# A change to a kernel

A Trainium2 kernel in raw Bass. Each change is traced through the code before it is run; then its result is given, and at the end why.

## The inputs

From the reference program:

~~~python
D_MODEL = 2048
BATCH = 1
SEQ = 256
DEPTH = 1
N_DN_HEADS = 8
DN_HEAD_DIM = 128
DN_WIDTH = N_DN_HEADS * DN_HEAD_DIM
N_FOURIER_GROUPS = 8
FOURIER_GROUP_DIM = 128
FOURIER_WIDTH = N_FOURIER_GROUPS * FOURIER_GROUP_DIM
CONV_WIDTH = 5
CHUNK = 64
D_FF = 4 * D_MODEL
N_BRANCHES = 2
EPS = 1e-6
SPLIT_SIZES = (DN_WIDTH, DN_WIDTH, DN_WIDTH, DN_WIDTH, FOURIER_WIDTH, 4 * N_DN_HEADS, N_BRANCHES * D_MODEL)
IN_WIDTH = int(sum(SPLIT_SIZES))
SPLIT_POINTS = tuple(int(s) for s in np.cumsum(SPLIT_SIZES)[:-1])
N_MEM = 256
BRANCH_W = 1024
N_BRANCH = 3
CHUNK_2 = 128
SG_GROUPS = 8
SG_GROUP_W = BRANCH_W // SG_GROUPS
SSM_GROUP_W = 16
SSM_GROUPS = BRANCH_W // SSM_GROUP_W
SSM_STATE = 64
XA_HEADS = 4
XA_HEAD_DIM = BRANCH_W // XA_HEADS
N_IN = 7 * BRANCH_W + N_BRANCH * D_MODEL
DT_MIN = 1e-3
DT_MAX = 1e-1
EIG_CLIP = 1e-4
_drawn_inputs = setup_inputs
def setup_inputs(seed=0):
    out = dict(first_inputs(seed))
    for name, value in second_inputs(seed + 1).items():
        if name != "x":
            out[name + "_2"] = value
    return out
def setup_inputs(seed=0):
    import zlib
    import numpy as np
    out = dict(_drawn_inputs(seed))
    spreads = {}
    factors = {'g_mix': 3.306,
     'g_dn_head': 6.559,
     'mem_norm_g_2': 8.0,
     'sg_ln_g_2': 30.955,
     'sg_ln_b_2': 200.0,
     'ssm_a_re_2': 64.0,
     'ssm_a_im_2': 24.024,
     'ssm_log_dt_2': 27.656,
     'ssm_b_re_2': 33.912,
     'ssm_b_im_2': 34.272,
     'ssm_c_re_2': 32.52,
     'ssm_c_im_2': 34.688,
     'glu_w_2': 25.193,
     'glu_b_2': 200.0,
     'g_mlp': 8.0,
     'sg_b_2': 5.139,
     'ssm_d_2': 3.3}
    for name, (base, spread) in spreads.items():
        noise = np.random.default_rng([zlib.crc32(name.encode()), seed]).standard_normal(out[name].shape)
        drawn = base * np.exp(spread * noise) if base else spread * noise
        out[name] = __import__('jax').numpy.asarray(drawn.astype(out[name].dtype))
    for name, factor in factors.items():
        out[name] = (out[name] * factor).astype(out[name].dtype)
    return out
~~~

## The kernel

This version passes the check below. Parts that the changes do not touch are left out, as marked.

~~~python
from contextlib import ExitStack
import numpy as np
import concourse.bass as bass
from concourse import mybir
F32 = mybir.dt.float32
F32R = mybir.dt.float32r
ALU = mybir.AluOpType
ACT = mybir.ActivationFunctionType
AX = mybir.AxisListType
P = 128
T = 256
NT = T // P
D = 2048
KD = D // P
W = 1024
KW = W // P
HD = 128
NW = 512
KU = 4
# ... lines 20 to 61 left out
CHUNKS = weight_chunks()
# ... lines 63 to 70 left out
def end(name, n):
    return FIRST[INDEX[(name, n)] + 1]
# ... lines 73 to 121 left out
def schedule():
    s = {}
    put_at = lambda place, *step: s.setdefault(place, []).append(step)
    put = lambda slot, *step: put_at(2 * slot + 1, *step)
    f = end("w_f", 1)
    for part in range(4):
# ... lines 128 to 142 left out
        at = end("w_v", half)
# ... lines 144 to 147 left out
    put(end("w_gate_a", 3) - 1, "load_z")
    for k in range(8):
        put(end("w_gate_a", 3) + 1 if k < 2 else end("w_fourier" if k < 6 else "w_dn_up", (k - 2) % 4) + 1,
            "load_gate", k)
    at = 2 * end("w_gate_a", 3) - 1
    for part, place in enumerate((0, 2, 4, 6)):
# ... lines 154 to 156 left out
    put(end("w_dn_up", 0), "load_x")
    for n in range(4):
        if n:
# ... lines 160 to 166 stand in the diff
            for part in range(4):
                put_at(at + 1 + part, "turn_rows", "mlp", n, part, 4)
            put_at(at + 5, "turn_gain", "mlp", n)
# ... lines 170 to 172 left out
        at = 2 * end(f"w_mlp_down{NPIECE - 1}", 0) + 3 + 8 * n
        for part in range(8):
            put_at(at + part, "turn_rows", "pre", n, part, 2)
# ... lines 176 to 187 stand in the diff
            put_at(2 * e + 9 + part, "mem_turn", t, part)
        for n in range(4):
            put_at(2 * e + 10 + 4 * n, "mem_stats", t, n)
# ... lines 191 to 193 left out
        put(e + 12, "mem_root", t)
    put(end("w_mlp_up", 3) + 20, "load_mem", 1)
    put(end("w_o", 3) + 1, "mlp_root")
# ... lines 197 to 205 left out
    put(a + 1, "final_root")
    for k in range(4):
        put(a + 11 + k, "final_scale", k)
# ... lines 209 to 216 stand in the diff
    a = end("w2_bx", 1) + 1
    put(a - 1, "load_u")
    put(a, "load_b")
    put(a, "ssm_u")
    for i in range(17):
        for part, place in enumerate((0, 2, 3, 5)):
            put_at(2 * (a + 3) + 1 + SSM_PLACES * i + place, "ssm", i, part)
    a += 3 + -(-SSM_PLACES * 17 // 2)
    for i, name in enumerate(("load_av", "load_ln_gb", "load_au", "load_ag")):
        put(a - 1 + i, name)
    put(a + 4, "load_km")
    for part in range(3):
        put_at(2 * a + 4 + 2 * part, "sg_norm", part)
# ... lines 230 to 241 stand in the diff
        put(a + 4 + 3 * h, "xa_score", h)
        put(a + 5 + 3 * h, "xa_prob", h)
        put(a + 6 + 3 * h, "xa_out", h)
    assert a + 16 < end("w2_gate2", 3)
    put(a + 16, "load_xg")
    for k in range(12):
        j, n = (0, 2, 1)[(k - 2) // 4], (k - 2) % 4
        put(end("w2_gate2", 3) + 1 if k < 2 else end(f"w_branch{j}", n) + 1, "load_gate2", k)
    put(end("glu_w", 1), "load_bg")
    put(end("w_branch1", 0), "load_post_g")
    put(end("w2_gate2", 3) - 3, "xa_gate")
    put(end("glu_w", 1), "glu_rest")
    put(end("glu_w", 1) + 2, "glu_gate")
    at = 2 * end("w2_gate2", 3) + 1
    for part in range(16):
        put_at(at + part, "turn_plain", "xo", part)
    put_at(at + 17, "plain_hi", "xo")
    put_at(at + 19, "plain_lo", "xo")
    at = 2 * end("w_branch0", 3) - 1
    for part in range(8):
# ... lines 262 to 270 left out
    def done(self, *names):
        self.count += 1
        for n in names:
            self.new[n] = (self.key, self.count)
        return 1
    def engine_of(self, name):
        return self.old[name][0] if self.old else "act"
    def at(self, *names):
        marks = [self.old[n] if self.old else ("act", 1) for n in names]
        assert len({key for key, _ in marks}) == 1, names
        return max(value for _, value in marks)
# ... lines 282 to 284 left out
KB = 1024
def build(nc, t_in, out, old, new):
    with ExitStack() as ctx:
        sem = lambda n: ctx.enter_context(nc.semaphore(n))
# ... lines 289 to 291 left out
        def at(name, off, shape, dt=F32):
            return nc.alloc_sbuf_tensor_at(name, shape, dt, offset=base + off)
# ... lines 294 to 305 left out
        b_hi, b_lo = [], []
# ... lines 307 to 309 left out
        b_raw = [at(f"b{i}_raw", bb + (16 * i + 8) * KB, [P, KW, T]) for i in range(2)]
# ... lines 311 to 357 left out
        y_rows = region("y_rows", 0, [P, NT, D])
# ... lines 359 to 381 left out
        av = region("av", 0, [P, NT, W])
# ... lines 383 to 386 left out
        km_rows = region("km_rows", 40, [P, NT, W])
        kmT = region("kmT", 0, [P, KW, T])
        vm = region("vm", 40, [P, NT, W])
        xq_rows = region("xq_rows", 8, [P, NT, W])
        xqT = region("xqT", 32, [P, KW, T])
# ... lines 392 to 395 left out
        glu = region("glu", 40, [P, NT, W])
        bg_rows = region("bg_rows", 48, [P, NT, W])
        acc = ctx.enter_context(nc.psum_tensor("acc", [P, 2, NT, NW], F32))
        banks = ctx.enter_context(nc.psum_tensor("banks", [P, 4, NW], F32))
        spilled = nc.dram_tensor("spilled", [len(SPILLS), NT, P, NW], F32).ap()
        act_done, dve_done, pool_done, pe_done = (sem(f"{e}_done") for e in ("act", "dve", "pool", "pe"))
        done = {"act": act_done, "dve": dve_done, "pool": pool_done, "pe": pe_done}
# ... lines 403 to 406 left out
        pe_used = sem("pe_used")
# ... lines 408 to 410 left out
        loaded = {n: sem(f"loaded_{n}") for n in (
            "x_0", "x_1", "x_2", "x_3", "small", "rest", "w_sc", "level", "dft", "z", "gate0", "gate1", "x2", "mem", "g_final", "c",
            "u", "b_in", "av", "au", "ag", "ln_gb", "w_sg", "km", "vm", "xq", "xg",
            "glu_b", "bg", "post_g")}
# ... lines 415 to 450 left out
        def wide_jobs(rows, dst, mode, gains=None, ts_=range(NT), kts=KD):
            return [(rows_src(rows, t, kt), dst(kt, t), mode, gains and wide(gains[:, kt:kt + 4], P))
# ... lines 453 to 456 left out
        A_FREE = {"heads": end("w_gate_a", 3), "mlp": end("w_dn_up", 3), "pre": end("w_mlp_up", 2 * NPIECE - 1)}
        JOBS = {
# ... lines 459 to 462 left out
            "y": wide_jobs(y_rows, b_dst, "plain"),
            "mlp": wide_jobs(x_rows, a_dst, "gain", cols["g_mlp"]),
            "merge": wide_jobs(y_rows, b_dst, "plain"),
        }
        mem_piece = lambda t, n: [x[:, 4 * n:4 * n + 4, t * P:(t + 1) * P] for x in (m_raw, m_hi, m_lo)]
        a_piece = lambda t, n: [x[:, 4 * n:4 * n + 4, t * P:(t + 1) * P] for x in (a_raw, a_hi, a_lo)]
        TURN_GAIN = {"mlp": cols["g_mlp"], "pre": pre_gain}
# ... lines 470 to 475 stand in the diff
            if name in ("w_o", "w_out"):
                return lambda k: (b_hi[k // KW][:, k % KW, :], b_lo[k // KW][:, k % KW, :])
            if name in ("w_fourier", "w_branch0"):
                return lambda k: (b_hi[0][:, k, :], b_lo[0][:, k, :])
            if name in ("glu_w",):
                return lambda k: (b_hi[1][:, k, :], b_lo[1][:, k, :])
            if name.startswith("w_mlp_down"):
                i = int(name[10:]) % 2
                return lambda k: (b_hi[i][:, k, :], b_lo[i][:, k, :])
            if name.startswith("xa_w"):
                return lambda k: (m_hi[:, k, :], m_lo[:, k, :])
            first = KW if name == "w_branch1" else 0
            return lambda k: (a_hi[:, first + k, :], a_lo[:, first + k, :])
# ... lines 489 to 504 left out
        def _(sp):
            me = Side("sp", sp, done, old, new)
            def weight(n):
                if n >= RAW:
                    sp.wait_ge(pe_used, n - RAW + 1)
                sp.dma_start(raw[:, n % RAW, :], t_in["w"][n]).then_inc(landed[n % RAW], 16)
            def load(dst, src, landing):
                sp.dma_start(dst, src).then_inc(landing, 16)
            def load_spilled(dst, matrix, n, landing):
                for t in range(NT):
                    k = (NT * SPILL_OF[INDEX[(matrix, n)]] + t) % RAW
                    sp.wait_ge(spill_stored[k], spills_until(matrix, n, t))
                sp.dma_start(dst, spill(matrix, n)).then_inc(landing, 16)
# ... lines 518 to 520 left out
            def load_z():
                sp.wait_ge(pe_done, me.at("scan1.3.out.PE"))
                sp.wait_ge(dve_done, me.at("scan1.3.out.DVE"))
                load_rows(z_rows[:, :, :, :].rearrange("p t h c -> p t (h c)"), "w_z", loaded["z"])
            def load_gate(k):
                m = "w_gate_f" if k < 4 else "w_gate_a"
                if k < 2:
                    for n in (2, 3):
                        for t in range(NT):
                            sp.wait_ge(spill_stored[(2 * n + t) % RAW], spills_until("w_gate_a", n, t))
                elif k < 6:
                    sp.wait_ge(dve_emptied, emptied(INDEX[("w_fourier", k - 2)], "dve"))
                else:
                    sp.wait_ge(dve_done, me.at(f"w_dn_up{k - 6}.y"))
                load_spilled(gate_in[:, k % 2], m, k % 4, loaded[f"gate{k % 2}"])
            def load_x():
                sp.wait_ge(act_done, me.at("heads.hi"))
                sp.wait_ge(dve_done, me.at("heads.lo"))
                load(x_rows[:, :, :], t_in["x"].rearrange("t p n -> p t n"), loaded["x2"])
# ... lines 540 to 545 stand in the diff
                load(mem_rows[:, :], t_in["mem"][t], loaded["mem"])
            def load_g_final():
                sp.wait_ge(pe_used, end(f"w_mlp_down{NPIECE - 2}", 3))
                load(gain[:, :], t_in["g_final"], loaded["g_final"])
            def load_c():
                sp.wait_ge(dve_done, me.at("pre.T"))
                load(c_in[:, 0], t_in["c_re"], loaded["c"])
                load(c_in[:, 1], t_in["c_im"], loaded["c"])
            def load_u():
                sp.wait_ge(dve_done, me.at("pre.T"))
                load_rows(u_rows, "w2_bx", loaded["u"])
            def load_b():
                for t in range(NT):
                    sp.wait_ge(spill_stored[2 + t], spills_until("xa_wk", 1, t))
                load(b_in[:, :, :, :], t_in["b_in"], loaded["b_in"])
            def load_av():
                sp.wait_ge(pe_done, me.at("ssm16.y"))
                sp.wait_ge(dve_done, me.at("ssm15.DVE"))
                sp.wait_ge(pool_done, me.at("ssm15.POOL"))
                load_rows(av, "w2_av", loaded["av"])
                load(w_sg[:, :, :], t_in["w_sg"], loaded["w_sg"])
# ... lines 567 to 573 stand in the diff
                load_rows(xq_rows, "w2_xq", loaded["xq"])
            def load_xg():
                sp.wait_ge(act_done, me.at("xa3.out"))
                sp.wait_ge(pe_done, me.at("xa3.score"))
                load_rows(xg_rows, "w2_xg", loaded["xg"])
                load(glu_b[:, :], t_in["glu_b"], loaded["glu_b"])
            def load_gate2(k):
                j, n = (0, 2, 1)[k // 4], k % 4
                if k < 2:
                    for c in (2, 3):
                        for t in range(NT):
                            sp.wait_ge(spill_stored[(2 * c + t) % RAW], spills_until("w2_gate2", c, t))
                elif k < 6:
                    sp.wait_ge(dve_emptied, emptied(INDEX[("w_branch0", k - 2)], "dve"))
                else:
                    sp.wait_ge(dve_done, me.at(f"w_branch{(0, 2, 1)[(k - 2) // 4]}{(k - 2) % 4}.y"))
                load_spilled(gate_in[:, k % 2], f"w2_gate{j}", n, loaded[f"gate{k % 2}"])
            def load_bg():
                sp.wait_ge(pe_done, me.at("gelu_rows.T"))
                load_rows(bg_rows, "w2_bg", loaded["bg"])
            def load_post_g():
                sp.wait_ge(dve_done, me.at("glu.T"))
                load(post_gain[:, :], t_in["post_g"], loaded["post_g"])
            def store(i):
                k = SPILL_OF[i]
                for t in range(NT):
                    sp.wait_ge(act_emptied, emptied(i, "act") - NT + t + 1)
                    b = (NT * k + t) % RAW
                    src = stage_b if CHUNKS[i][0].startswith("xa_w") else stage
                    sp.dma_start(spilled[k, t], src[:, b, :]).then_inc(spill_stored[b], 16)
# ... lines 604 to 636 left out
            for t, n0, n1 in FINAL_DVE:
                sp.wait_ge(dve_done, me.at(f"out{t}{n0}"))
                sp.dma_start(out[0, t * P:(t + 1) * P, n0 * NW:n1 * NW], y_rows[:, t, n0 * NW:n1 * NW])\
                    .then_inc(out_stored, 16)
            sp.wait_ge(out_stored, 16 * len(FINAL_DVE))
        @block.scalar
        def _(act):
# ... lines 644 to 646 left out
            def split(n):
                act.wait_ge(landed[n % RAW], 16 * (n // RAW + (n % RAW > 0)))
                if n >= HIGH:
                    act.wait_ge(pe_used, n - HIGH + 1)
                act.activation(w_hi[:, n % HIGH, :], raw[:, n % RAW, :], ACT.Copy)\
                   .then_inc(hi_split, 1)
            def quarter(n, k):
                c = slice(k * NW, (k + 1) * NW)
                act.wait_ge(landed[n] if n else quarter_landed[k], 16)
                act.activation(w_hi[:, n, c], raw[:, n, c], ACT.Copy).then_inc(early_hi, 1)
            def job(tag, j):
                src, dst, mode, g = JOBS[tag][j]
# ... lines 659 to 676 left out
            def mem_hi(t, n):
                turned_rows, hi, _ = mem_piece(t, n)
                act.wait_ge(dve_done, me.at(f"mem{t}.{n}.gain"))
                act.activation(hi, turned_rows, ACT.Copy).then_inc(act_done, me.done(f"mem{t}.{n}.hi", f"mem{t}.hi"))
            def turn_hi(tag, n):
                act.wait_ge(pe_used, A_FREE[tag])
# ... lines 683 to 687 left out
            def rows_in(tag, n):
                if tag in A_FREE:
                    act.wait_ge(pe_used, A_FREE[tag])
# ... lines 691 to 699 left out
            def heads_in(j):
                act.wait_ge(pe_used, A_FREE["heads"])
# ... lines 702 to 706 left out
            def empty(i):
# ... lines 708 to 710 left out
                act.wait_ge(pe_used, FIRST[i + 1])
# ... lines 712 to 719 left out
                for t in range(NT):
                    src, func = acc[:, i % 2, t, :], ACT.Copy
# ... lines 722 to 728 left out
                    elif name == "w_mlp_up":
                        dst, func = hidden[:, t, (n % 2) * NW:(n % 2 + 1) * NW], ACT.Relu
# ... lines 731 to 737 left out
                    act.activation(dst, src, func, scale=rms(norm, t)).then_inc(act_emptied, 1)
            def tables():
                act.wait_ge(loaded["rest"], 16)
                act.wait_ge(loaded["w_sc"], 16)
# ... lines 742 to 747 stand in the diff
                for q, t in halves():
                    at = (slice(None), slice(4 * q, 4 * q + 4), slice(t * P, (t + 1) * P))
                    act.activation(hi[at], raw_rows[at], ACT.Copy).then_inc(act_done, me.done(f"{tag}.hi"))
            def scalars(part):
                if part == 0:
                    act.wait_ge(pe_done, me.at("scT.proj"))
                    act.activation(scT[0:32, :], bank_of("scT", 0)[0:32, 0:T], ACT.Copy)\
# ... lines 755 to 810 left out
            def conv_back(half, x):
                for t in range(NT):
                    act.wait_ge(pe_done, me.at(f"v{half}.T{t}"))
                    for c in range(2):
                        rs = slice(64 * c, 64 * c + 64)
                        act.activation(v_mix[rs, (t + c) % 2], four(bank_of(f"v{half}", t)[rs, :]), ACT.Copy)\
                            .then_inc(act_done, me.done(f"v{half}.rows{t}"))
# ... lines 818 to 838 left out
            def ssm_small(part):
                T_ = lambda i: ssm_t[:, i, :]
                if part == 0:
                    act.wait_ge(pe_used, end(f"w_mlp_down{NPIECE - 1}", 3))
# ... lines 843 to 849 left out
            def ssm_u():
                for j in range(4):
                    t, q = j // 2, j % 2
                    act.wait_ge(pe_done, me.at(f"uT.{j}.T"))
                    act.activation(uT[:, 4 * q:4 * q + 4, t * P:(t + 1) * P], four(bank_of("uT", j)), ACT.Copy)\
# ... lines 855 to 861 left out
            def gelu_turn():
                act.wait_ge(act_done, me.here())
                act.wait_ge(pe_done, me.at("sg_mix.PE"))
# ... lines 865 to 872 stand in the diff
                    act.activation(dst[:, 4 * q:4 * q + 4, t * P:(t + 1) * P], four(bank_of(tag, j)), ACT.Copy,
                        scale=scale)\
                        .then_inc(act_done, me.done(f"{tag}.{j}.t"))
            def xa_score(h):
# ... lines 877 to 883 left out
            def xa_prob(h):
                act.wait_ge(pe_done, me.at(f"xa{h}.PT"))
                act.activation(flat(probT[:, :, :]), bank_of("xp", h), ACT.Copy)\
                    .then_inc(act_done, me.done(f"xa{h}.pT"))
            def xa_out(h):
                act.wait_ge(pe_done, me.at(f"xa{h}.O"))
                act.activation(flat(xqT[:, 2 * h:2 * h + 2, :]), bank_of("xo_", h), ACT.Copy)\
                    .then_inc(act_done, me.done(f"xa{h}.out"))
            def glu_rest():
                act.wait_ge(dve_emptied, emptied(INDEX[("glu_w", 1)], "dve"))
                act.activation(flat(glu[:, :, :]), flat(glu[:, :, :]), ACT.Sigmoid)\
                    .then_inc(act_done, me.done("glu.sig"))
            steps = {"tables": tables, "scalars": scalars, "decays": decays, "fourier": fourier, "conv_in": conv_in, "conv_silu": conv_silu, "conv_root": conv_root,
# ... lines 897 to 899 left out
                     "x_in": lambda n: rows_in("x", n), "y_in": lambda n: rows_in("y", n),
                     "mlp_in": lambda n: rows_in("mlp", n) if n == 3 else None,
                     "merge_in": lambda n: rows_in("merge", n), "mem_hi": mem_hi, "turn_hi": turn_hi,
                     "x_root": lambda: root("x", RMS["x"], NT), "mlp_root": lambda: root("mlp", RMS["mlp"], NT),
                     "mem_root": lambda t: root(f"mem{t}", RMS["mem"] + t, 1),
                     "final_root": lambda: root("final", RMS["final"], NT),
                     "pre_root": lambda: root("pre", RMS["pre"], NT),
# ... lines 907 to 914 stand in the diff
            def slot_work(n):
                run_steps(me, steps, 2 * n)
                if n + AHEAD < UNITS:
# ... lines 918 to 927 left out
        def _(pool):
# ... lines 929 to 1027 left out
            def ssm_small(part):
# ... lines 1029 to 1031 left out
                pool.wait_ge(dve_done, me.at("pre.lo"))
                pool.wait_ge(pe_used, end("xa_wk", 1))
# ... lines 1034 to 1044 left out
        def _(dve):
# ... lines 1046 to 1048 left out
            def split(n):
                dve.wait_ge(hi_split, n + 1 - EARLY)
                dve.tensor_tensor(w_lo[:, n % RAW, :], raw[:, n % RAW, :], w_hi[:, n % HIGH, :].bitcast(F32),
                                  ALU.subtract).then_inc(lo_split, 1)
# ... lines 1053 to 1057 left out
            def job(tag, j, part=None):
                src, dst, mode, g = JOBS[tag][j]
                if mode == "plain":
                    dve.wait_ge(act_done, me.at(f"{tag}.{j}.hi"))
                    dve.tensor_tensor(dst[1], four(bank_of(tag, j)), dst[0].bitcast(F32), ALU.subtract)\
                        .then_inc(dve_done, me.done(f"{tag}.{j}.lo", f"{tag}.lo"))
# ... lines 1064 to 1069 left out
                if mode == "gain" and part != "lo":
                    if ts_user[k]:
                        dve.wait_ge(act_done, me.at(f"{ts_user[k]}.hi"))
                        if part == "tmp":
                            dve.wait_ge(dve_done, me.at(f"{ts_user[k]}.lo"))
# ... lines 1075 to 1082 left out
                dve.tensor_tensor(dst[1], four(ts[:, k, :]), dst[0].bitcast(F32), ALU.subtract)\
                    .then_inc(dve_done, me.done(f"{tag}.{j}.lo", f"{tag}.lo"))
                ts_user[k] = f"{tag}.{j}"
            def turn_strips(rows, raw_rows, first, count, done_as):
                for o in range(first, first + count):
                    strip, d = o // 4, o % 4
                    at, to = slice(32 * strip, 32 * strip + 32), slice(32 * d, 32 * d + 32)
                    src = rows[at].rearrange("p t (k d i) -> p d t k i", d=4, i=32)[:, d]
                    dst = raw_rows[to].rearrange("p k (t c) -> p t k c", t=NT)[:, :, :, at]
                    dve.transpose(dst, src).then_inc(dve_done, me.done(*done_as))
# ... lines 1093 to 1099 left out
            def turn_rows(tag, n, part, count):
                if part == 0:
                    name = "w_o" if tag == "mlp" else f"w_mlp_down{NPIECE - 1}"
                    dve.wait_ge(dve_emptied, emptied(INDEX[(name, n)], "dve"))
                    dve.wait_ge(pe_used, A_FREE[tag])
# ... lines 1105 to 1112 left out
            def turn_lo(tag, n):
                for t in range(NT):
                    turned_rows, hi, lo = a_piece(t, n)
                    dve.wait_ge(act_done, me.at(f"{tag}.{2 * n + t}.hi"))
                    dve.tensor_tensor(lo, turned_rows, hi.bitcast(F32), ALU.subtract)\
                        .then_inc(dve_done, me.done(f"{tag}.{2 * n + t}.lo", f"{tag}.lo"))
            def mem_turn(t, part):
# ... lines 1120 to 1123 left out
                src = mem_rows[at, :].rearrange("p (k d i) -> p d k i", d=4, i=32)[:, d]
                dst = m_raw[to, :, t * P + 32 * strip:t * P + 32 * strip + 32]
                dve.transpose(dst, src).then_inc(dve_done, me.done(f"mem{t}.T"))
# ... lines 1127 to 1131 left out
            def mem_lo(t, n):
                turned_rows, hi, lo = mem_piece(t, n)
                dve.wait_ge(act_done, me.at(f"mem{t}.{n}.hi"))
                dve.tensor_tensor(lo, turned_rows, hi.bitcast(F32), ALU.subtract)\
                    .then_inc(dve_done, me.done(f"mem{t}.lo"))
            def hidden_lo(p, j, t):
                turned_rows, hi, lo = piece(p, j, t)
                dve.wait_ge(act_done, me.at(f"hidden{p}.{j}.{t}.hi"))
                dve.tensor_tensor(lo, turned_rows, hi.bitcast(F32), ALU.subtract)\
                    .then_inc(dve_done, me.done(f"hidden{p}.{j}.lo"))
            def heads_in(j):
                dve.wait_ge(pe_used, A_FREE["heads"])
                job("heads", j)
            def stats_in(rows, n, base=0):
                for t, r in enumerate(rows):
                    o = base + 24 * t + 6 * n
                    dve.bn_stats(st_[:, o:o + 6], r[:, n * NW:(n + 1) * NW]).then_inc(dve_done, me.done())
# ... lines 1149 to 1166 left out
            def rows_in(tag, n):
# ... lines 1168 to 1171 left out
                if tag in A_FREE:
                    dve.wait_ge(pe_used, A_FREE[tag])
# ... lines 1174 to 1204 left out
            def final_scale(k):
# ... lines 1206 to 1214 left out
                for n in (2 * h, 2 * h + 1):
                    o = 24 * t + 6 * n
                    dve.bn_stats(st_[:, o:o + 6], x_rows[:, t, n * NW:(n + 1) * NW]).then_inc(dve_done, me.done())
# ... lines 1218 to 1225 left out
            def empty(i):
# ... lines 1227 to 1229 left out
                dve.wait_ge(pe_used, FIRST[i + 1])
# ... lines 1231 to 1233 left out
                for t in range(NT):
                    src = acc[:, i % 2, t, :]
# ... lines 1236 to 1262 left out
                    else:
                        if n == 0 and t == 0:
                            dve.wait_ge(loaded["post_g"], 16)
                            dve.wait_ge(pe_done, me.at("merge.T"))
                        o = 24 * t + 6 * n
                        dve.bn_stats(st_[:, o:o + 6], src).then_inc(dve_done, me.done())
# ... lines 1269 to 1277 left out
            def scalars(part):
# ... lines 1279 to 1289 left out
                if part == 3:
                    dve.wait_ge(act_done, me.at("sc.ln", "sc.ealog"))
                    dve.wait_ge(dve_done, me.here())
                    dve.tensor_tensor(xa, xa, tmp_b, ALU.subtract).then_inc(dve_done, me.done())
# ... lines 1294 to 1296 left out
            def fourier(g):
                if g >= 1:
                    dve.wait_ge(act_done, me.at(f"fourier{g}.hi"))
                    dve.tensor_tensor(b_lo[0][:, g - 1, :], bank_of("f_out", g)[:, 0:T],
                        b_hi[0][:, g - 1, :].bitcast(F32), ALU.subtract)\
                        .then_inc(dve_done, me.done(f"fourier{g}.lo"))
# ... lines 1303 to 1453 left out
            def heads_norm(part):
                rows = lambda x: x[:, :, :, :].rearrange("p t h c -> p (t h) c")
                dve.wait_ge(dve_done, me.here())
                if part == 0:
                    dve.wait_ge(pe_done, me.at("scan1.3.out.PE"))
                    dve.tensor_tensor(rows(heads), rows(o_rows), rows(o_rows), ALU.mult).then_inc(dve_done, me.done())
                if part == 1:
                    dve.tensor_reduce(st_[:, 64:80], rows(heads), AX.X, ALU.add).then_inc(dve_done, me.done())
# ... lines 1462 to 1474 left out
                if part == 3:
                    dve.wait_ge(loaded["z"], 32)
                    dve.tensor_tensor(rows(heads), rows(heads), rows(z_rows), ALU.mult)\
                        .then_inc(dve_done, me.done("heads.rows"))
            def ssm_small(part):
                T_ = lambda i: ssm_t[:, i, :]
                re, im = T_(8), cols["a_im"]
                if part == 0:
# ... lines 1483 to 1492 left out
                    dve.tensor_scalar(T_(9), T_(9), MAGIC, MAGIC, ALU.add, ALU.subtract).then_inc(dve_done, me.done())
# ... lines 1494 to 1502 left out
                if part == 1:
# ... lines 1504 to 1557 left out
                    dve.tensor_tensor(T_(20), T_(20), T_(21), ALU.subtract).then_inc(dve_done, me.done())
                    dve.wait_ge(dve_done, me.here())
                    dve.tensor_tensor(T_(20), T_(20), T_(18), ALU.mult).then_inc(dve_done, me.done())
                if part == 2:
                    dve.wait_ge(pe_used, end("xa_wk", 1))
# ... lines 1563 to 1583 left out
                if part >= 3:
# ... lines 1585 to 1616 left out
                    dve.tensor_tensor(new_cur[0], T_(26), T_(27), ALU.subtract).then_inc(dve_done, me.done())
                    dve.wait_ge(dve_done, me.here())
                    dve.tensor_scalar(new_cur[1], T_(28), 2.0, None, ALU.mult).then_inc(dve_done, me.done())
            def ssm(i, part):
# ... lines 1621 to 1624 left out
                if i <= 15 and part == 0:
# ... lines 1626 to 1636 left out
                    dve.tensor_tensor(pr[3], bu[0], s_, ALU.mult).then_inc(dve_done, me.done(f"ssm{i}.turned"))
# ... lines 1638 to 1670 left out
            def sg_norm(part):
                rows = [av[:, t, :] for t in range(NT)]
                if part == 0:
                    dve.wait_ge(loaded["av"], 32)
# ... lines 1675 to 1677 left out
                if part == 1:
                    dve.wait_ge(act_done, me.at("sgn.rinv"))
                    for t in range(NT):
                        dve.tensor_scalar(rows[t], rows[t], st_[:, 48 + 2 * t:49 + 2 * t], st_[:, 64 + t:65 + t],
                                          ALU.subtract, ALU.mult).then_inc(dve_done, me.done())
# ... lines 1683 to 1686 left out
                if part == 2:
                    dve.wait_ge(dve_done, me.here())
                    dve.tensor_tensor(av[:, :, :], av[:, :, :], many(ln_gb[:, 1, :], NT), ALU.add)\
                        .then_inc(dve_done, me.done("sg.vn"))
            def sg_mix(part):
                if part == 0:
                    dve.wait_ge(pe_done, me.at("sg_mix.PE"))
                    for j in range(4):
                        t, q = j // 2, j % 2
                        dve.tensor_tensor(four(av[:, t, q * NW:(q + 1) * NW]), four(bank_of("sgm", j)),
                                          wide(cols["sg_b"][:, 4 * q:4 * q + 4], P), ALU.add)\
                            .then_inc(dve_done, me.done("sg.biased"))
# ... lines 1699 to 1703 left out
                if part == 2:
                    dve.wait_ge(dve_done, me.here())
                    dve.wait_ge(loaded["ag"], 32)
                    dve.tensor_tensor(flat(av[:, :, :]), flat(av[:, :, :]), flat(ag[:, :, :]), ALU.mult)\
                        .then_inc(dve_done, me.done("sg.gated"))
            def gelu_turn():
                dve.wait_ge(act_done, me.at("gelu.hi"))
                dve.tensor_tensor(b_lo[1][:, :, :], uT[:, :, :], b_hi[1][:, :, :].bitcast(F32), ALU.subtract)\
                    .then_inc(dve_done, me.done("gelu.lo"))
            def xa_score(h):
# ... lines 1714 to 1727 left out
            def xa_gate():
                dve.wait_ge(act_done, me.at("xa3.out"))
                dve.wait_ge(loaded["xg"], 32)
# ... lines 1731 to 1742 stand in the diff
                    if tag == "xo":
                        t = o // 16
# ... lines 1745 to 1751 stand in the diff
                raw_rows, hi, lo = PLAIN[tag]
                dve.wait_ge(act_done, me.at(f"{tag}.hi"))
                for q, t in halves():
                    at = (slice(None), slice(4 * q, 4 * q + 4), slice(t * P, (t + 1) * P))
                    dve.tensor_tensor(lo[at], raw_rows[at], hi[at].bitcast(F32), ALU.subtract)\
                        .then_inc(dve_done, me.done(f"{tag}.lo"))
            def glu_rest():
                dve.wait_ge(act_done, me.at("glu.sig"))
                for j in range(4):
                    t, q = j // 2, j % 2
                    dve.wait_ge(pe_done, me.at(f"gr.{j}.T"))
                    o = glu[:, t, q * NW:(q + 1) * NW]
                    dve.tensor_tensor(o, o, bank_of("gr", j), ALU.mult).then_inc(dve_done, me.done())
            def glu_gate():
                dve.wait_ge(dve_done, me.here())
                dve.wait_ge(loaded["bg"], 32)
                dve.tensor_tensor(flat(glu[:, :, :]), flat(glu[:, :, :]), flat(bg_rows[:, :, :]), ALU.mult)\
                    .then_inc(dve_done, me.done("glu.rows"))
            def tables():
# ... lines 1771 to 1773 left out
                dve.tensor_tensor(flat(w_sc_lo[:, :, :]), w_sc[:, :], flat(w_sc_hi[:, :, :]).bitcast(F32), ALU.subtract)\
                    .then_inc(dve_done, me.done("w_sc.lo"))
            steps = {"tables": tables, "scalars": scalars, "fourier": fourier, "conv_in": conv_in,
                     "conv_norm": conv_norm, "conv_root": conv_root, "key_rows": key_rows, "decay": decay, "turn": turn, "solve_x": solve_x,
                     "scan_in": scan_in, "scan_out": scan_out, "heads_norm": heads_norm, "heads_in": heads_in,
                     "x_in": lambda n: rows_in("x", n), "y_in": lambda n: rows_in("y", n), "x_stats": x_stats,
# ... lines 1780 to 1782 left out
                     "merge_in": lambda n: rows_in("merge", n),
# ... lines 1784 to 1786 left out
                     "mlp_root": lambda: inverse("mlp", NT, 4, RMS["mlp"]),
                     "mem_root": lambda t: inverse(f"mem{t}", 1, 4, RMS["mem"] + t, 96),
# ... lines 1789 to 1795 stand in the diff
            def slot_work(n):
                run_steps(me, steps, 2 * n)
                if n + AHEAD < UNITS:
# ... lines 1799 to 1803 left out
            last, cs = len(CHUNKS) - 1, slice(3 * NW, 4 * NW)
            for t in range(NT):
                src = acc[:, last % 2, t, :]
                if t == 0:
                    dve.wait_ge(pe_done, me.at("last.t0"))
                else:
                    dve.wait_ge(pe_used, UNITS)
                o = 24 * t + 18
                dve.bn_stats(st_[:, o:o + 6], src).then_inc(dve_done, me.done())
                inverse(f"out{t}", 1, 4, RMS["out"] + t, 24 * t)
                dve.tensor_tensor(y_rows[:, t, cs], src, post_gain[:, cs], ALU.mult).then_inc(dve_done, me.done(f"y_last{t}"))
# ... lines 1815 to 1822 left out
        def _(pe):
# ... lines 1824 to 1835 left out
            def operand_ready(name, u):
                tag = {"w_f": "x", "w_o": "y", "w_mlp_up": "mlp", "w2_bx": "pre", "w_out": "merge"}.get(name)
                if tag and (name != "w_f" or u >= EARLY):
                    pe.wait_ge(act_done, me.at(f"{tag}.{2 * u + 1}.hi"))
                    pe.wait_ge(dve_done, me.at(f"{tag}.{2 * u + 1}.lo"))
# ... lines 1841 to 1846 left out
                if tag:
                    pe.wait_ge(act_done, me.at(f"{tag}.hi"))
                    pe.wait_ge(dve_done, me.at(f"{tag}.lo"))
            def unit(n, part):
# ... lines 1851 to 1869 left out
                for k, t in order:
# ... lines 1871 to 1873 left out
                    hi, lo = op(KU * u + k)
# ... lines 1875 to 1878 left out
                    first, last = u == 0 and k == 0, u == units - 1 and k == KU - 1
# ... lines 1880 to 1883 left out
                    if n < EARLY:
                        pe.wait_ge(dve_done, me.at(f"x.{2 * u + t}.lo"))
# ... lines 1886 to 1888 left out
                if part == 1:
                    ins.then_inc(pe_used, 1)
            def job(tag, j):
                src, _, mode, _ = JOBS[tag][j]
# ... lines 1893 to 1900 left out
            def y_in(n):
                pe.wait_ge(dve_done, me.at(f"w_dn_up{n}.y"))
# ... lines 1903 to 1910 left out
            def merge_in(n):
                pe.wait_ge(dve_done, me.at(f"w_branch1{n}.y"))
                job("merge", 2 * n)
                job("merge", 2 * n + 1)
            def heads_in(j):
                pe.wait_ge(dve_done, me.at("heads.rows"))
                job("heads", j)
            def scalars(part):
                if part == 0:
                    pe.wait_ge(loaded["rest"], 16)
                    pe.wait_ge(act_done, me.at("w_sc.hi"))
                    pe.wait_ge(dve_done, me.at("w_sc.lo"))
# ... lines 1923 to 2082 left out
            def turned(tag, src, readers="t"):
                for j in range(4):
                    t, q = j // 2, j % 2
                    b = take_bank(tag, j, f"{tag}.{j}.{readers}")
                    for r in range(4):
                        ins = pe.transpose(b[:, r * P:(r + 1) * P], src(t, 4 * q + r), ident)
                    ins.then_inc(pe_done, me.done(f"{tag}.{j}.T", f"{tag}.T"))
# ... lines 2090 to 2098 left out
            def ssm(i, part):
# ... lines 2100 to 2112 left out
                if i >= 1 and part == 1:
# ... lines 2114 to 2119 left out
                    for z in range(2):
                        for g in range(2):
                            rs = slice(64 * (j % 2) + 32 * g, 64 * (j % 2) + 32 * g + 32)
# ... lines 2123 to 2125 left out
            def sg_mix(part):
                if part:
                    return
                pe.wait_ge(dve_done, me.at("sg.vn"))
                pe.wait_ge(pool_done, me.at("w_sg.masked"))
                for j in range(4):
                    t, q = j // 2, j % 2
                    b = take_bank("sgm", j, "sg.biased")
                    for r in range(4):
                        g = 4 * q + r
# ... lines 2136 to 2142 stand in the diff
                        ins = pe.matmul(b[:, t * T:(t + 1) * T], xqT[:, 2 * h + k, t * P:(t + 1) * P], kmT[:, 2 * h + k, :],
                                        start=k == 0, stop=k == 1)
                ins.then_inc(pe_done, me.done(f"xa{h}.S", f"xa{h}.score"))
            def xa_prob(h):
# ... lines 2147 to 2161 left out
            def glu_rest():
                for j in range(4):
                    t, q = j // 2, j % 2
                    b = take_bank("gr", j, "glu.rows")
# ... lines 2166 to 2174 stand in the diff
            steps = {"scalars": scalars, "decays": decays, "fourier": fourier, "conv_in": conv_in, "conv_norm": conv_norm,
                     "conv_back": conv_back, "key_rows": key_rows, "gram": gram, "decay": decay, "turn": turn,
                     "solve_y": solve_y, "solve_x": solve_x, "scan_in": scan_in, "scan_new": scan_new,
# ... lines 2178 to 2184 stand in the diff
            x_in(0)
            def slot_work(n):
                unit(n, 0)
# ... lines 2188 to 2193 left out
def chunk_of(st, d):
    c = st if d == 0 else 3 - st
    return c, c // 2, slice(64 * (c % 2), 64 * (c % 2) + 64)
def stream(a):
    k, n = a.shape
    return a.reshape(k // (KU * P), KU, P, n // NW, NW).transpose(3, 0, 2, 1, 4).reshape(-1, P, UE)
# ... lines 2200 to 2266 left out
~~~

## The check

Each version is built for the chip and then run in the instruction-level simulator with its race detector on. The run must end, and the outputs must be finite and agree with the reference within bounds. A version can fail by a data race, a semaphore race, a deadlock, NaN or inf, wrong values, a read of memory that it has not written, or a refusal by the build. The simulator fills memory that was never written with NaN and refuses most reads of bytes that still belong to an earlier tile. The race detector takes semaphore waits and drains, with what follows from them, as order. Queue order serves between TensorE's matmuls and transposes, except in the row-tile case below; on another engine it does not order a compute instruction's write after an earlier compute instruction's read, whatever the distance. It also counts as data races, when nothing orders them, two engines on one PSUM bank and 32-partition quadrant, reads included; two matmuls from different row tiles of one tiling mode into one bank and quadrant; and two Pool instructions in which different Q7 cores both read or both write the same 16 partitions, the cores being counted from each operand's start partition. A wait on an engine's compute instruction covers its earlier compute instructions. Most reads of SBUF or PSUM bytes last written under another tensor's name are refused, padding included.

## Change 1, to the kernel above

~~~diff
--- before.py
+++ after.py
@@ -160,7 +160,8 @@
             put_at(0 if n == 1 else 2 * n - 3, "x_in", n)
         if n >= EARLY:
             put_at(2 * n - 4, "x_scaled", n)
-        put_at(2 * end("w_dn_up", n) + 2, "y_in", n)
+        if n:
+            put_at(2 * end("w_dn_up", n) + 2, "y_in", n)
         at = 2 * end("w_o", n) + 1
         put_at(at, "mlp_in", n)
         if n < 3:
@@ -176,12 +177,19 @@
         put_at(at + 9, "turn_gain", "pre", n)
         put_at(at + 10, "turn_hi", "pre", n)
         put_at(at + 12, "turn_lo", "pre", n)
-        put_at(2 * end("w_branch1", n) + 2, "merge_in", n)
+        if n:
+            put_at(2 * end("w_branch1", n) + 2, "merge_in", n)
     put_at(7, "x_stats")
     put_at(8, "x_root")
     put_at(8, "tables")
     f = end("w_dn_up", 3)
     put(f + 1, "load_mem", 0)
+    for tag, name in (("y", "w_dn_up"), ("merge", "w_branch1")):
+        at = 2 * end(name, 0) + 2
+        for part in range(6):
+            put_at(at + part, "turn_first", tag, part)
+        put_at(at + 6, "first_hi", tag)
+        put_at(at + 8, "first_lo", tag)
     for t in range(NT):
         e = end("w_mlp_up", 3 + 4 * t)
         for part in range(16):
@@ -209,8 +217,8 @@
     put(a + 15, "pre_root")
     p = NPIECE - 1
     put(end(f"w_mlp_down{p}", 2) - 2, "load_g_final")
-    put(end("xa_wv", 1) + 2, "ssm_small", 0)
-    put(end("xa_wv", 1) + 4, "ssm_small", 1)
+    put(end("xa_wv", 0) - 2, "ssm_small", 0)
+    put(end("xa_wv", 0) + 1, "ssm_small", 1)
     for part in range(2, 11):
         put_at(2 * end("xa_wk", 1) - 2 + 2 * part, "ssm_small", part)
     put(end("xa_wk", 1) - 1, "load_c")
@@ -230,12 +238,12 @@
         put_at(2 * a + 11 + 2 * part, "sg_mix", part)
     for part in range(8):
         put_at(2 * a + 17 + part, "turn_plain", "sg", part)
+        put_at(2 * a + 25 + part, "turn_plain", "km", part)
     put_at(2 * a + 26, "plain_hi", "sg")
     put_at(2 * a + 28, "plain_lo", "sg")
     put(a + 10, "gelu_turn")
     a = max(a + 13, end("w2_xg", 1) + 1)
     put(a - 1, "load_xq")
-    put(a, "xa_k")
     put(a + 1, "load_vm")
     put(a + 2, "xa_q")
     for h in range(4):
@@ -470,6 +478,7 @@
         piece = lambda p, j, t: [x[p % 2][:, 4 * j:4 * j + 4, t * P:(t + 1) * P] for x in (b_raw, b_hi, b_lo)]
         PLAIN = {"sg": (b_raw[0][:, :, :], b_hi[0][:, :, :], b_lo[0][:, :, :]),
                  "xo": (a_raw[:, 0:KW, :], a_hi[:, 0:KW, :], a_lo[:, 0:KW, :]),
+                 "km": (kmT[:, :, :],),
                  "glu": (a_raw[:, KW:, :], a_hi[:, KW:, :], a_lo[:, KW:, :])}
         halves = lambda: [(q, t) for q in range(2) for t in range(NT)]
         def operand(name):
@@ -540,6 +549,7 @@
             def load_mem(t):
                 if t == 0:
                     sp.wait_ge(pe_done, me.at("y.T"))
+                    sp.wait_ge(dve_done, me.at("y.first.T"))
                 else:
                     sp.wait_ge(dve_done, me.at("mem0.T"))
                     sp.wait_ge(dve_done, me.at("mem0.inv"))
@@ -567,7 +577,7 @@
             def load_km():
                 load_rows(km_rows, "xa_wk", loaded["km"])
             def load_vm():
-                sp.wait_ge(pe_done, me.at("km.T"))
+                sp.wait_ge(dve_done, me.at("km.T"))
                 load_rows(vm, "xa_wv", loaded["vm"])
             def load_xq():
                 sp.wait_ge(dve_done, me.at("sg.gated"))
@@ -742,6 +752,11 @@
                 act.activation(flat(w_sc_hi[:, :, :]), w_sc[:, :], ACT.Copy).then_inc(act_done, me.done("w_sc.hi"))
                 act.wait_ge(loaded["level"], 16)
                 act.activation(levels[:, :], level_in[:, :], ACT.Copy).then_inc(act_done, me.done("levels"))
+            def first_hi(tag):
+                act.wait_ge(dve_done, me.at(f"{tag}.first.T"))
+                for t in range(NT):
+                    at = (slice(None), slice(0, 4), slice(t * P, (t + 1) * P))
+                    act.activation(b_hi[0][at], b_raw[0][at], ACT.Copy).then_inc(act_done, me.done(f"{tag}.{t}.hi"))
             def plain_hi(tag):
                 raw_rows, hi, _ = PLAIN[tag]
                 act.wait_ge(dve_done, me.at(f"{tag}.T"))
@@ -865,8 +880,6 @@
                 act.wait_ge(dve_done, me.at("sg.gated"))
                 act.activation(b_hi[1][:, :, :], uT[:, :, :], ACT.Copy).then_inc(act_done, me.done("gelu.hi"))
             def turned(tag, dst, scale):
-                if tag == "km":
-                    act.wait_ge(dve_done, me.at("sg.T"))
                 for j in range(4):
                     t, q = j // 2, j % 2
                     act.wait_ge(pe_done, me.at(f"{tag}.{j}.T"))
@@ -907,8 +920,8 @@
                      "hidden_square": hidden_square,
                      "ssm_small": ssm_small, "ssm_u": ssm_u, "ssm": ssm,
                      "sg_norm": lambda part: root("sgn", 64, NT) if part == 0 else None,
-                     "gelu_turn": gelu_turn, "plain_hi": plain_hi,
-                     "xa_k": lambda: turned("km", kmT, 1.0), "xa_q": lambda: turned("xq", xqT, 1.0 / 16),
+                     "gelu_turn": gelu_turn, "plain_hi": plain_hi, "first_hi": first_hi,
+                     "xa_q": lambda: turned("xq", xqT, 1.0 / 16),
                      "xa_score": xa_score, "xa_prob": xa_prob, "xa_out": xa_out,
                      "glu_rest": glu_rest}
             rows_in("x", 0)
@@ -1731,12 +1744,27 @@
                 dve.tensor_tensor(xqT[:, :, :].rearrange("p (h t) c -> p h t c", t=NT), xqT[:, :, :].rearrange("p (h t) c -> p h t c", t=NT),
                     xg_rows[:, :, :].rearrange("p t (h c) -> p h t c", h=4), ALU.mult)\
                     .then_inc(dve_done, me.done("xo.rows"))
+            def turn_first(tag, part):
+                name = {"y": "w_fourier", "merge": "w_branch0"}[tag]
+                if part == 0:
+                    dve.wait_ge(pe_used, end(name, 3))
+                    dve.wait_ge(dve_done, me.at("w_dn_up0.y" if tag == "y" else "w_branch10.y"))
+                turn_strips(y_rows[:, :, 0:NW], b_raw[0][:, 0:4, :], 3 * part, min(3, 16 - 3 * part), (f"{tag}.first.T",))
+            def first_lo(tag):
+                for t in range(NT):
+                    at = (slice(None), slice(0, 4), slice(t * P, (t + 1) * P))
+                    dve.wait_ge(act_done, me.at(f"{tag}.{t}.hi"))
+                    dve.tensor_tensor(b_lo[0][at], b_raw[0][at], b_hi[0][at].bitcast(F32), ALU.subtract)\
+                        .then_inc(dve_done, me.done(f"{tag}.{t}.lo"))
             def turn_plain(tag, part):
                 raw_rows = PLAIN[tag][0]
                 if part == 0:
                     if tag == "xo":
                         dve.wait_ge(pe_used, end("w2_gate2", 3))
-                    dve.wait_ge(dve_done, me.at({"sg": "sg.gated", "xo": "xo.rows", "glu": "glu.rows"}[tag]))
+                    if tag == "km":
+                        dve.wait_ge(loaded["km"], 32)
+                    else:
+                        dve.wait_ge(dve_done, me.at({"sg": "sg.gated", "xo": "xo.rows", "glu": "glu.rows"}[tag]))
                 for o in range(2 * part, 2 * part + 2):
                     strip, d = o // 4 % 4, o % 4
                     at, to = slice(32 * strip, 32 * strip + 32), slice(32 * d, 32 * d + 32)
@@ -1745,7 +1773,7 @@
                         src = xqT[at, :, :].rearrange("p (h t) (m d i) -> p d t h m i", t=NT, m=2, i=32)[:, d, t]
                         dst = raw_rows[to].rearrange("p (h m) c -> p h m c", m=2)[:, :, :, t * P + 32 * strip:t * P + 32 * strip + 32]
                     else:
-                        src = (av if tag == "sg" else glu)[at, :, :].rearrange("p t (k d i) -> p d t k i", d=4, i=32)[:, d]
+                        src = {"sg": av, "km": km_rows, "glu": glu}[tag][at, :, :].rearrange("p t (k d i) -> p d t k i", d=4, i=32)[:, d]
                         dst = raw_rows[to].rearrange("p k (t c) -> p t k c", t=NT)[:, :, :, at]
                     dve.transpose(dst, src).then_inc(dve_done, me.done(f"{tag}.T"))
             def plain_lo(tag):
@@ -1789,7 +1817,7 @@
                      "final_root": final_root, "final_scale": final_scale, "pre_root": pre_root,
                      "hidden_turn": hidden_turn, "hidden_lo": hidden_lo,
                      "ssm_small": ssm_small, "ssm": ssm, "sg_norm": sg_norm, "sg_mix": sg_mix,
-                     "gelu_turn": gelu_turn, "xa_score": xa_score, "turn_plain": turn_plain, "plain_lo": plain_lo,
+                     "gelu_turn": gelu_turn, "xa_score": xa_score, "turn_plain": turn_plain, "turn_first": turn_first, "first_lo": first_lo, "plain_lo": plain_lo,
                      "xa_gate": xa_gate, "glu_rest": glu_rest, "glu_gate": glu_gate}
             dve.wait_ge(loaded["small"], 16)
             rows_in("x", 0)
@@ -2136,7 +2164,8 @@
                         ins = pe.matmul(b[:, r * P:(r + 1) * P], w_sg[:, g, :], av[:, t, g * P:(g + 1) * P], start=True, stop=True)
                     ins.then_inc(pe_done, me.done(f"sg_mix.{j}", "sg_mix.PE"))
             def xa_score(h):
-                pe.wait_ge(act_done, me.at("km.3.t", "xq.3.t"))
+                pe.wait_ge(dve_done, me.at("km.T"))
+                pe.wait_ge(act_done, me.at("xq.3.t"))
                 b = take_bank("xs", h, f"xa{h}.exp")
                 for t in range(NT):
                     for k in range(2):
@@ -2166,9 +2195,6 @@
                     for r in range(4):
                         ins = pe.transpose(b[:, r * P:(r + 1) * P], uT[:, 4 * q + r, t * P:(t + 1) * P], ident)
                     ins.then_inc(pe_done, me.done(f"gr.{j}.T", "gelu_rows.T"))
-            def xa_k():
-                pe.wait_ge(loaded["km"], 32)
-                turned("km", lambda t, k: km_rows[:, t, k * P:(k + 1) * P])
             def xa_q():
                 pe.wait_ge(loaded["xq"], 32)
                 turned("xq", lambda t, k: xq_rows[:, t, k * P:(k + 1) * P])
@@ -2178,7 +2204,7 @@
                      "scan_out": scan_out,
                      "heads_in": heads_in, "x_in": x_in, "y_in": y_in, "mlp_in": mlp_in,
                      "ssm_u": ssm_u, "ssm": ssm, "sg_mix": sg_mix,
-                     "xa_k": xa_k, "xa_q": xa_q, "xa_score": xa_score, "xa_prob": xa_prob,
+                     "xa_q": xa_q, "xa_score": xa_score, "xa_prob": xa_prob,
                      "xa_out": xa_out, "glu_rest": glu_rest,
                      "merge_in": merge_in}
             pe.wait_ge(loaded["small"], 16)
~~~

### Trace

1. The hunks, in order.
 - Schedule: `y_in` and `merge_in` are dropped for n = 0. `turn_first` parts 0–5, `first_hi` and `first_lo` are added for both tags. `ssm_small` parts 0 and 1 move earlier. `turn_plain "km"` parts 0–7 go to places 2a+25..2a+32, and `xa_k` is dropped.
 - `PLAIN["km"] = (kmT,)`.
 - Sync: `load_mem(0)` also waits `y.first.T`. `load_vm` waits DVE's `km.T` instead of PE's.
 - Scalar: `first_hi` reads `b_raw[0]` and writes `b_hi[0]`. `turned` loses the wait on `sg.T`. The step table changes.
 - Vector: `turn_first` takes `y_rows` columns 0–511 to `b_raw[0][:,0:4]`. `first_lo` writes `b_lo[0]`. `turn_plain` gains a km wait and source `km_rows`. The step table changes.
 - Tensor: `xa_score` waits DVE's `km.T`. `xa_k` and its banks go.

2. `turn_first` shapes. Counts are min(3, 16-3*part) = 3,3,3,3,3,1, so o runs 0..15, all sixteen strip/d pairs. Source for o=0: partitions 0–31, t=2, k=4, i=32. Destination `[:, 0:4, :]`: partitions 0–31, t=2, k=4, c=32. Both are fp32 SBUF operands, and the same helper is already used. The shapes agree.

3. Are the `turn_first` inputs ready and the outputs free? For y, part 0 waits `pe_used` at `end("w_fourier",3)` and `w_dn_up0.y`. The first covers PE's reads of `b_hi[0]` and `b_lo[0]` for `w_fourier`; the second covers the rows. For merge the same holds with `w_branch0` and `w_branch10.y`. `first_hi` waits `{tag}.first.T`, whose mark is the last transpose. `first_lo` waits each `{tag}.{t}.hi`, which follows that same wait on ACT, so it also covers the `b_raw` write.

4. Does PE see the new first piece? For `w_o` and `w_out`, u=0 asks for `{tag}.1.hi` and `{tag}.1.lo`. `first_hi` and `first_lo` record t=1 under exactly these names, and t=0 is issued before it, so the wait covers it. Bank counting after the removal of y.0, y.1, merge.0 and merge.1 lives in `take_bank`, which is left out.

5. Could `y_rows` be overwritten while `turn_first` reads it? For `w_out` chunk 0, DVE's `empty` follows a wait on `pe_used` for that chunk. PE reached it only after `merge.1.lo`, a DVE instruction later than the transposes, so they are covered. `load_mem(0)` at slot `end("w_dn_up",3)+1` now waits `y.first.T`, issued at the places after `end("w_dn_up",0)`. No cycle shows.

6. `ssm_small` moves by a few slots. ACT's part 0 still waits `end(w_mlp_down…,3)`. The other waits of parts 0 and 1 are partly left out, so nothing can be decided about them beyond that.

7. Now km. `region("av", 0, [P, NT, W])` is 2·1024·4 = 8192 bytes at offset 0. `region("kmT", 0, [P, KW, T])` is 8·256·4 = 8192 bytes at offset 0. They are the same bytes. `km_rows` is at 40, disjoint.

8. Who reads `av` last? PE's `sg_mix` does, and DVE waited for `sg_mix.PE` in `sg_mix(0)`, which closes that reader. Then DVE's own sg transposes read it at places 2a+17..2a+24. In the old code ACT wrote `kmT`, after `act.wait_ge(dve_done, me.at("sg.T"))`. That wait is removed, and the writer is now DVE.

9. What does the new writer wait for? `turn_plain("km", 0)` has only `dve.wait_ge(loaded["km"], 32)`. The km load comes from `load_km` at slot a+4, before any sg transpose, so its arrival says nothing about them. Parts 1–7 have no wait at all.

10. Do the exact bytes meet? sg o=4s'+d' reads partitions 32s'.. and, in each 128-element group of `av`, columns 32d'..32d'+31. km o=4s+d writes partitions 32d.. and columns 32s..32s+31 of each such group (element k·256 + t·128 + 32s + c). They meet for s'=d, d'=s.
 - km o=0 (place 2a+25) meets sg o=0 (2a+17).
 - km o=1 (2a+25) meets sg o=4 (part 2, 2a+19).
 - km o=3 (part 1, 2a+26) meets sg o=12 (part 6, 2a+23): partitions 96–127, columns 0–31 of every group.
 - km o=15 (part 7, 2a+32) meets sg o=15 (2a+24).

11. Could some wait between 2a+23 and 2a+26 cover sg o=12 indirectly? `sg_mix` ends at 2a+15. `gelu_turn`, at slot a+10 (place 2a+21), waits `gelu.hi`, which goes back only to `sg.gated`. `plain_hi "sg"` waits `sg.T` at 2a+26, but on ACT. DVE waits on its mark `sg.hi` in `plain_lo` at 2a+28, after km parts 0–2, and after part 3 too, since the km part is put first at that place.

12. What about the weight pipeline? DVE's `split` waits `hi_split`. ACT's split waits `pe_used >= n - HIGH + 1`, and PE needed the matching `lo_split`, which covers earlier DVE work only several slots back. From 2a+23 to 2a+26 is about one and a half slots, so only the split of slot a+12 falls between. A DVE `empty` waits `pe_used` too, but that unit's `lo_split` was issued AHEAD slots earlier. HIGH and AHEAD are not printed. The older pair o=0, eight places apart, might be covered; o=12 against km o=3 would need nearly immediate feedback.

13. Does the Vector queue itself order them? The stated check does not let queue order serve for a write after an earlier read on this engine, whatever the distance. The Trainium skill's VectorE page also says that its DRAIN is a start-to-start gap and no data-visibility fence. The pair is therefore unordered.

14. Km's readers: `xa_score` waits DVE `km.T` and ACT `xq.3.t`. `load_vm` overwrites `km_rows` after `km.T`. Both are covered. Deadlock: km waits only for a DMA issued at slot a+4, and nothing in that chain waits for km.

15. Forecast: the new first-piece path should hold on the printed lines. The km transposes should be reported as writing `kmT` over `av` while DVE's sg transposes have no ordering ahead of them. This does not depend on timing, since the detector goes by waits. A data race is expected, met at km part 0 or 1. The remaining doubt is an indirect wait in left-out lines.

Verdict before the run: it fails with a data race (chance of passing: 14 in 100).

### Result

The version failed with a data race.

~~~text
RaceCondition: Single-core race (core 0)
WRITE(kmT_125) without proper synchronization with prior op READ(av_119) which is DVE instruction #1773, but this WRITE is only synchronized with DVE instructions through #1772.
Prior Instruction I-6774 : DVE StreamTranspose out=[dt.float32@b0_raw_59_set+32:[[2048, 32], [128, 2], [256, 8], [1, 32]]] in=[dt.float32@av_119_set+65536:[[2048, 32], [128, 16], [1, 32]]]  update:S[dve_done]++1
Current Instruction I-6796 : DVE StreamTranspose out=[dt.float32@kmT_125_set+65536:[[2048, 32], [128, 2], [256, 8], [1, 32]]] in=[dt.float32@km_rows_124_set+32:[[2048, 32], [128, 16], [1, 32]]]  update:S[dve_done]++1
~~~

## Trying a fix

Steps 9 and 10 found it: READ(av_119), DVE #1773, is sg o=4, and WRITE(kmT_125), ordered only through #1772, is km o=1. Km part 0 must wait for `sg.T`, the mark of the last sg transpose, which covers all later parts too.

~~~diff
--- before.py
+++ after.py
@@ -1764,4 +1764,5 @@
                     if tag == "km":
                         dve.wait_ge(loaded["km"], 32)
+                        dve.wait_ge(dve_done, me.at("sg.T"))
                     else:
                         dve.wait_ge(dve_done, me.at({"sg": "sg.gated", "xo": "xo.rows", "glu": "glu.rows"}[tag]))
~~~

The last sg transpose stands at place 2a+24 and the first km transpose at 2a+25, so the wait is for earlier Vector work: it cannot deadlock, and it puts every sg read before every km write. No count or space changes. The remaining risk is a second fault behind this one, likely in the earlier `ssm_small` parts, whose regions and waits are partly left out, or in the first-piece path. Neither shows one on printed lines. Chance of passing: 87 in 100.

The patched version passed the check.

The run confirms the added wait: the whole changed kernel passed in the simulator, though it was not run on a chip. The patch cures the fault. It keeps every part of the change. The first-piece path and the earlier `ssm_small` parts passed along with it, but no run tested them alone. No printed line shows another place to mend.

## Why change 1 failed

The rule comes from the stated check: on this engine a wait or a drain orders a write after an earlier read, and queue order does not count. In the passing kernel ACT wrote `kmT` behind `act.wait_ge(dve_done, me.at("sg.T"))`, which protected the sg reads of `av`.

On a chip harm is unlikely: the Trainium skill's TensorE page calls VectorE strict FIFO, and at least twelve transposes lie between the pair. Not run on a chip.

The trace in hindsight. Steps 7 to 10 decided it, and they hold: the shared bytes, the deleted `sg.T` wait, a km part 0 that waits only for the load, and the very pair of the message. The forecast's "km part 0 or 1" was part 0.

Step 12 rested on the unprinted `HIGH` and `AHEAD` and left open how far indirect waits reach. The message settles that: far enough for km o=0 over sg o=0 to go unreported, but not as far as sg o=4. Steps 4 and 6 also leaned on left-out lines (`take_bank`, the waits of `ssm_small`). The patched version passed, which closes those doubts for the simulator.

To carry over. When a write into an aliased buffer moves to another engine, list the waits deleted with the old writer and check that a wait or a drain, direct or through another engine, still puts the new one after every reader of the old tensor. Under this checker that holds even when that reader sits on the new writer's own Vector queue.
